# A change to a kernel

A Trainium2 kernel in raw Bass. Each change is traced through the code before it is run; then its result is given, and at the end why.

## The inputs

From the reference program:

~~~python
D_MODEL = 1024
BATCH = 1
SEQ = 128
DEPTH = 1
DEC_BATCH = 1
DEC_SEQ = 256
PAST_LEN = 128
GRID_W = 64
N_HEADS_A = 8
HEAD_DIM_A = 64
D_ATT = N_HEADS_A * HEAD_DIM_A
KH_MAX = 8
KW = 16
Q_BLOCK = 128
D_RNN = 512
N_RG_BLOCKS = 8
RG_BLOCK = D_RNN // N_RG_BLOCKS
CONV_W = 4
CONV_PAD = (2, 1)
RG_C = 8.0
N_EXPERTS = 64
TOP_K = 8
N_GROUPS = 8
TOPK_GROUP = 4
D_EXPERT = 256
D_SHARED = 256
ROUTED_SCALE = 2.5
N_MOD = 6
EPS = 1e-6
NEG = -1e30
D_IN = 3 * D_ATT + 2 * D_RNN + 2 * D_MODEL
SPLITS = (D_ATT, 2 * D_ATT, 3 * D_ATT, 3 * D_ATT + D_RNN, 3 * D_ATT + 2 * D_RNN, 3 * D_ATT + 2 * D_RNN + D_MODEL)
kernel_name = "hybrid_natten_rglru_moe_diffusion_step"
~~~

The reference program's inputs, by name, type and shape:

~~~text
x_prompt: float32 [1, 128, 1024]
x_sample: float32 [1, 256, 1024]
cache_k: float32 [1, 1, 128, 8, 64]
cache_v: float32 [1, 1, 128, 8, 64]
state_h_fwd: float32 [1, 1, 512]
state_h_bwd: float32 [1, 1, 512]
c: float32 [1, 1024]
c_ctx: float32 [1024]
norm1_g: float32 [1, 1024]
norm2_g: float32 [1, 1024]
final_g: float32 [1024]
w_ada: float32 [1, 1024, 6144]
b_ada: float32 [1, 6144]
w_in: float32 [1, 1024, 4608]
rpb: float32 [1, 8, 15, 31]
conv_w: float32 [1, 4, 512]
conv_b: float32 [1, 512]
rg_wa: float32 [1, 2, 8, 64, 64]
rg_ba: float32 [1, 2, 512]
rg_wx: float32 [1, 2, 8, 64, 64]
rg_bx: float32 [1, 2, 512]
rg_lam: float32 [1, 2, 512]
w_pa: float32 [1, 512, 1024]
w_pb: float32 [1, 512, 1024]
w_out: float32 [1, 1024, 1024]
w_router: float32 [1, 1024, 64]
b_router: float32 [1, 64]
w_gate_e: float32 [1, 64, 1024, 256]
w_up_e: float32 [1, 64, 1024, 256]
w_down_e: float32 [1, 64, 256, 1024]
w_gate_s: float32 [1, 1024, 256]
w_up_s: float32 [1, 1024, 256]
w_down_s: float32 [1, 256, 1024]
~~~

## The kernel

This version passes the check below. Parts that the changes do not touch are left out, as marked.

~~~python
from contextlib import ExitStack
import concourse.bass as bass
from concourse import mybir
F32 = mybir.dt.float32
BF16 = mybir.dt.bfloat16
I32 = mybir.dt.int32
F32R = mybir.dt.float32r
ALU = mybir.AluOpType
ACT = mybir.ActivationFunctionType
AX = mybir.AxisListType.X
P = 128
D = 1024
KD = D // P
# ... lines 14 to 18 left out
GW = 64
KH, KW = 8, 16
DRNN = 512
CT = DRNN // P
NE, TOPK, NG = 64, 8, 8
GE = NE // NG
# ... lines 25 to 29 left out
CAP = P
HALF = P // 2
# ... lines 32 to 44 left out
NSIDE, NLATE = 2 * FIRST_BLK, 2 * LATER_BLK
# ... lines 46 to 57 left out
LOWEST = -3.0e38
CH = 256
# ... lines 60 to 66 stand in the diff
                norm1_g, norm2_g, final_g, w_ada, b_ada, w_in, rpb, conv_w, conv_b,
                rg_wa, rg_ba, rg_wx, rg_bx, rg_lam, w_pa, w_pb, w_out,
# ... lines 69 to 71 left out
    with ctx:
        KB = 1024
        arena = ctx.enter_context(nc.sbuf_tensor("arena", [P, 207 * 256 + 200], F32))
        base = 16512
        def at(name, shape, kb, dt=F32):
            return nc.alloc_sbuf_tensor_at(name, shape, dt, offset=int(base + kb * KB))
        def sem(name):
            return ctx.enter_context(nc.semaphore(name))
        bank = [ctx.enter_context(nc.psum_tensor(f"bank{i}", [P, 512], F32)) for i in range(8)]
        x_sb = at("x_sb", [P, TT, D], 0)
        gate_ffn = at("gate_ffn", [P, 2, D], 24)
# ... lines 83 to 85 left out
        def little(name, shape, dt=F32, size=4):
            n = 1
            for s in shape[1:]:
                n *= s
            t = at(name, shape, place[0], dt)
            place[0] += ((n * size + 31) // 32 * 32) / KB
            assert place[0] <= limit[0], name
            return t
# ... lines 94 to 101 stand in the diff
        g2_sb = little("g2_sb", [P, KD])
        mod_t = little("mod_t", [P, 6, KD, 2])
# ... lines 104 to 131 left out
        EX = 44
        SLOTS, HIGHS = 4, 2
        chunk_raw = ([at(f"chunk_raw{i}", [P, 2048], EX + 8 * i) for i in range(SLOTS)]
# ... lines 135 to 159 left out
        gate_mix = at("gate_mix", [P, 2, D], 12)
# ... lines 161 to 167 left out
        oa_t = at("oa_t", [P, 4, NTOK], EX + 147.5)
        oa_lo = at("oa_lo", [P, 4, NTOK], EX + 147.5, F32R)
# ... lines 170 to 177 stand in the diff
        col_mask = at("col_mask", [P, GW], 22.5)
        xg = [at(f"xg{i}", [P, D], 12 + 4 * i) for i in range(2)]
# ... lines 180 to 239 left out
        fill = little("fill", [P, NSIDE])
        seq_expert = at("seq_expert", [1, NSEQ], EX + 162.5, I32)
        ffn = [at(f"ffn{t}", [P, D], EX + 4 * t) for t in range(TT)]
        squared = [at(f"squared{t}", [P, D], EX + 24 + 4 * t) for t in range(TT)]
        place_r = at("place_r", [P, NTOK], EX + 112, F32R)
        tok_no = at("tok_no", [P, NTOK], EX + 113.5)
        y_hi = at("y_hi", [P, D], EX + 116, F32R)
        y_lo = at("y_lo", [P, D], EX + 120, F32R)
# ... lines 248 to 253 stand in the diff
        chunks = [("ada", i) for i in range(8)] + [("in", j) for j in in_order[:4]] + pair(0) + [("in", j) for j in in_order[4:6]]
        for j in range(1, 8):
# ... lines 256 to 258 left out
        slot, ring_next = [], 2
        for kind, i in chunks:
# ... lines 261 to 266 left out
        number = {c: n for n, c in enumerate(chunks)}
        project_of = [(j, m) for j in in_order for m in range({4: 1, 5: TT}.get(j, 2))]
        VALUE_BANK = (2, 3, 1)
        through = {j: n + 1 for n, (j, m) in enumerate(project_of)}
        NPROJ, FIRST_G = len(project_of), through[5]
        used = [{"ada": ("ada_mm", i + 1), "in": ("w_mm", through.get(i, 0) if kind == "in" else 0),
                 "pa": ("merge_mm", 8 * i + 4), "pb": ("merge_mm", 8 * i + 8), "out": ("out_mm", 3 * (i + 1))}[kind] for kind, i in chunks]
        splits = [n for n, (kind, i) in enumerate(chunks) if kind != "ada" and (kind, i) != ("in", in_order[0])]
        split_no = {n: j for j, n in enumerate(splits)}
        arrival, so_far = [], [0] * (SLOTS + 2)
        for n, (kind, i) in enumerate(chunks):
            so_far[slot[n]] += 16
# ... lines 279 to 297 stand in the diff
        gu_ready = [sem(f"gu_ready{i}") for i in range(RING)]
        dn_ready = [sem(f"dn_ready{i}") for i in range(RING)]
# ... lines 300 to 302 left out
            def go(ins):
                count[0] += 1
                ins.then_inc(s, 1)
                eng.wait_ge(s, count[0])
# ... lines 307 to 330 left out
        def sides_at(u, first):
            cut = WIDE if kind_of(u, first) == "M" else HALF
# ... lines 333 to 335 left out
        def col_of(u, first):
# ... lines 337 to 345 stand in the diff
        assert EPG % RING == 0
# ... lines 347 to 385 left out
        def _(sp):
            def load_weights(n):
                kind, i = chunks[n]
                dst, loaded = chunk_raw[slot[n]], chunk_loaded[slot[n]]
                if before_in_slot[n] is not None:
# ... lines 391 to 405 stand in the diff
                                 w_in[0].rearrange("(p k) n -> p k n", k=KD)[:, 4 * (i - 4):4 * (i - 4) + 4, at_c:at_c + DATT]).then_inc(loaded, 16)
                elif kind == "in":
                    sp.dma_start(by_k, w_in[0].rearrange("(p k) n -> p k n", k=KD)[:, :, cols]).then_inc(loaded, 16)
                elif kind in ("pa", "pb"):
                    w = w_pa if kind == "pa" else w_pb
                    sp.dma_start(dst[:, :].rearrange("p (k n) -> p k n", k=4),
                                 w[0].rearrange("(k p) n -> p k n", p=P)[:, :, 512 * i:512 * i + 512]).then_inc(loaded, 16)
                else:
                    at_k, at_c = 4 * (i % 2), 512 * (i // 2)
                    sp.dma_start(dst[:, :].rearrange("p (k n) -> p k n", k=4),
                                 w_out[0].rearrange("(k p) n -> p k n", p=P)[:, at_k:at_k + 4, at_c:at_c + 512]).then_inc(loaded, 16)
# ... lines 417 to 485 left out
        def _(pool):
            go = link(pool, S["pool_step"])
            go(pool.memset(ident[:, :], 0.0))
            pool.affine_select(out=ident[:, :], in_=ident[:, :], compare_op=ALU.not_equal, fill=1.0, base=0,
                               pattern=[[-1, P]], channel_multiplier=1).then_inc(S["ident_made"], 1)
# ... lines 491 to 502 left out
            for r in range(2):
                rows = slice(GW * r, GW * r + GW)
                low = col_mask[rows, 0:GW - KW]
                go(pool.affine_select(out=low, in_=low, compare_op=ALU.is_ge, fill=-BIG, base=KW // 2,
                                      pattern=[[1, GW - KW]], channel_multiplier=-1))
                high = col_mask[rows, KW:GW]
                ins = pool.affine_select(out=high, in_=high, compare_op=ALU.is_ge, fill=-BIG, base=KW // 2 - 1 - KW,
                                         pattern=[[-1, GW - KW]], channel_multiplier=1)
                ins.then_inc(S["mask_made"], 1)
            pool.wait_ge(S["mask_made"], 2)
            pool.memset(xr_pad[:, :, 0:2], 0.0).then_inc(S["zero_filled"], 1)
            pool.memset(xr_pad[:, :, NCTX + 2:LAT0 + 2], 0.0).then_inc(S["zero_filled"], 1)
            pool.memset(xr_pad[:, :, RC + 2:RC + 3], 0.0).then_inc(S["zero_filled"], 1)
            pool.wait_ge(S["consts"], 3)
            for t in range(TT):
# ... lines 518 to 530 stand in the diff
                pool.dma_start(vec_rows[at_row:at_row + n, :], ap.rearrange("a (t p) -> (a t) p", p=P)).then_inc(S["vec_loaded"], 16)
                at_row += n
            pool.wait_ge(S["rpb_loaded"], 7 * 16)
            go(pool.tensor_copy(rpb_rep[:, :, :], rpb_pad[:, :].unsqueeze(1).to_broadcast([7 * H, 8, P])))
            pool.wait_ge(S["zero_filled"], 3)
# ... lines 536 to 549 left out
            for kind, sides in enumerate((1, 2)):
                for back in range(2):
                    by_place = rank_of[:, 2 * kind + back, :].rearrange("p (h a e j) -> p h a e j", h=2, a=2, j=4)
                    step, behind = (-sides if back else sides), (2 if kind and back else 1)
                    for h in range(2):
# ... lines 555 to 558 left out
                            go(count(at_h[:, 0, 0:7, j], [[step, 7]], start + 7 * sides * j))
# ... lines 560 to 573 stand in the diff
            for back in range(2):
# ... lines 575 to 581 left out
            go(pool.affine_select(out=order_f[:, :], in_=order_f[:, :], compare_op=ALU.is_gt, fill=0.0, base=0,
                                  pattern=[[1, P]], channel_multiplier=-1))
            go(pool.affine_select(out=order_f[:, :], in_=order_f[:, :], compare_op=ALU.not_equal, fill=MARK, base=0,
                                  pattern=[[-1, P]], channel_multiplier=1))
            pool.tensor_copy(order_b[:, :], order_f[:, :]).then_inc(S["tables_made"], 1)
# ... lines 587 to 594 left out
            pool.tensor_tensor(key_col_bias[:, :], key_col_bias[:, :], fixed_col[:, :], ALU.add).then_inc(S["tables_made"], 1)
# ... lines 596 to 618 left out
            caps(shift[:, :], float).then_inc(S["tables_made"], 1)
# ... lines 620 to 662 left out
        def _(act):
# ... lines 664 to 667 left out
            act.dma_start(b_t[:, :, :], b_ada[0].rearrange("(i p k) -> p i k", i=6, k=KD)).then_inc(S["cond_loaded"], 16)
            def squares(n, junk, signal):
                for t in range(TT):
                    if n == 0:
                        act.wait_ge(rows_loaded[t], 16)
                    else:
                        act.wait_ge(S["out_done"], TT + t + 1)
                    act.activation(junk[:, t, :], x_sb[:, t, :], ACT.Square,
                                   accum_out=sumsq[:, n, t:t + 1]).then_inc(signal, 1)
            squares(0, xhat, S["squares_summed"])
# ... lines 678 to 686 stand in the diff
                for k in range(4 * half, 4 * half + 4):
                    ins = act.activation(h_t[:, k, 0:P], bank[k // 4][:, (k % 4) * P:(k % 4 + 1) * P], ACT.Identity,
                                         scale=scale1[:, k, 0:1], bias=mod_t[:, 0, k, 0:1])
                ins.then_inc(S["h_ctx"], 1)
            for half in range(2):
# ... lines 692 to 694 left out
                act.activation(h_hi[:, ks, :], h_t[:, ks, :], ACT.Copy).then_inc(S["h_high"], 1)
# ... lines 696 to 702 left out
            def evacuate(n):
# ... lines 704 to 707 left out
                    act.sem_inc(S["w_evac"], 1)
# ... lines 709 to 725 left out
                else:
                    ins = act.activation(gb[:, 2 * (j - 14) + m, :], src[:, 0:NTOK], ACT.Tanh, scale=0.5)
                ins.then_inc(S["w_evac"], 1)
            def split_after(i):
                split_high(act, number[("in", in_order[i + 2])])
            def grow(n, dst, by):
# ... lines 732 to 742 stand in the diff
            for n in range(4, 6):
                evacuate(n)
            split_after(2)
            act.wait_ge(S["decay_ready"], 1)
            for n in range(16):
                kind, d, t = n // 8, n // CT % 2, n % CT
                act.wait_ge(S["gates_mm"], n + 1)
# ... lines 750 to 779 left out
            act.wait_ge(S["ckt_mm"], 1)
            act.activation(ck_t[:, :, :].rearrange("p m s -> p (m s)"), bank[0][:, :], ACT.Copy).then_inc(S["ckt_evac"], 1)
            act.wait_ge(S["kn_mm"], 1)
            act.activation(k_new[:, :], bank[1][:, :], ACT.Copy).then_inc(S["kn_evac"], 1)
            evacuate(16)
            split_after(8)
# ... lines 786 to 792 stand in the diff
            act.dma_start(new_k[0, 0].rearrange("s h d -> s (h d)"), k_new[:, :]).then_inc(S["kv_stored"], 16)
            act.dma_start(new_v[0, 0].rearrange("s h d -> s (h d)"), v_sb[:, 0, :]).then_inc(S["kv_stored"], 16)
# ... lines 795 to 844 left out
            act.activation(h_last_rows[:, :], bank[6][0:8, 0:P], ACT.Copy).then_inc(S["hl_copied"], 1)
# ... lines 846 to 848 left out
            act.wait_ge(S["merge_done"], KD)
            act.dma_start(final_g_sb[:, :], final_g.rearrange("(a n) -> a n", a=1).to_broadcast([P, D])).then_inc(S["late_loaded"], 16)
            act.dma_start(router_b[:, :], b_router[0:1, :].to_broadcast([P, NE])).then_inc(S["late_loaded"], 16)
            act.dma_start(w_router_sb[:, :, :], w_router[0].rearrange("(p k) n -> p k n", k=KD)).then_inc(S["router_loaded"], 16)
# ... lines 853 to 859 stand in the diff
                               accum_out=sumsq[:, 1, t:t + 1]).then_inc(S["squares_summed"], 1)
            act.wait_ge(S["scale2_ready"], 1)
            for t in range(TT):
# ... lines 863 to 867 left out
                ins.then_inc(S["h2_act"], 1)
# ... lines 869 to 901 left out
            def rows_out(i, col, done, outs=(5, 6)):
                act.wait_ge(S["dn_half"], i + 1)
                act.wait_ge(S["idx_ready"], i + 1)
                for half in range(2):
                    if half:
                        act.wait_ge(S["dn_used"], done)
                    act.activation(y_hi[:, half * 512:half * 512 + 512], bank[outs[half]][:, :], ACT.Copy,
                                   scale=slot_gate[:, col:col + 1]).then_inc(S["y_ready" if half else "y_half"], 1)
            def block_turn(b, first, last=False):
                for u in range(BPG0 if first else BPG):
# ... lines 912 to 921 left out
                    if first and u == 1:
# ... lines 923 to 930 stand in the diff
                shared_out(n)
# ... lines 932 to 936 left out
            for t in range(TT):
                act.wait_ge(S["x2_ready"], t + 1)
# ... lines 939 to 945 left out
        def _(pe):
# ... lines 947 to 954 left out
            pe.wait_ge(S["ident_made"], 1)
            for t in range(TT):
                pe.wait_ge(S["xhat1"], t + 1)
                for k in range(KD):
                    dst = bank[k // 4][:, (k % 4) * P:(k % 4 + 1) * P] if t == 0 else \
# ... lines 960 to 1009 stand in the diff
                j, m = project_of[n]
                if n >= 2 and ks[0] == 0:
                    pe.wait_ge(S["w_evac"], n - 1)
                out = bank[2 + n % 2]
                if j == in_order[0]:
                    c = number[("in", j)]
                    if n == 0:
                        pe.wait_ge(chunk_loaded[slot[c]], arrival[c])
# ... lines 1018 to 1035 left out
                else:
# ... lines 1037 to 1039 left out
                    for k in ks:
                        mm = three_products(out[:, 0:NTOK], [a[:, k * CH + m * P:k * CH + (m + 1) * P] for a in w],
# ... lines 1042 to 1050 stand in the diff
                kind, d, t = n // 8, n // CT % 2, n % CT
                if n >= 4:
                    pe.wait_ge(S["gates_tanh"], n - 3)
                pe.matmul(bank[(0, 1, 4, 5)[n % 4]][:, 0:RC], block_w[:, d, kind, t, :], xc[:, t, :],
# ... lines 1055 to 1075 stand in the diff
                mm = pe.transpose(bank[0][:, m * P:(m + 1) * P], ck_raw[:, m * P:(m + 1) * P], ident[:, :])
            mm.then_inc(S["ckt_mm"], 1)
            pe.wait_ge(S["w_evac"], 16)
            for m in range(4):
# ... lines 1080 to 1096 stand in the diff
                    pe.wait_ge(S["exp_done"], 2 * s)
                of = lambda e: q_t[half_rows(e), q, t * P:(t + 1) * P]
# ... lines 1099 to 1308 left out
            def gate_up(u, b, first):
# ... lines 1310 to 1312 left out
                for k in range(KD):
                    for x in experts:
                        wide = gu[slot_of(x, first)][:, :].rearrange("p (g k n) -> p g k n", g=2, n=FE)
                        for at_x in tiles_of(x, u, first):
                            cols = slice(k * CAP + at_x.start, k * CAP + at_x.stop)
# ... lines 1318 to 1321 left out
            def down(u, b, first, outs=(bank[5], bank[6])):
# ... lines 1323 to 1329 left out
                for half in range(2):
                    for k in range(2):
                        for x in experts:
                            wc = slice(k * D + 512 * half, k * D + 512 * half + 512)
                            for at_x in tiles_of(x, u, first):
                                cols = slice(k * CAP + at_x.start, k * CAP + at_x.stop)
# ... lines 1336 to 1364 left out
            def place_ending(b):
# ... lines 1366 to 1393 left out
                for t, half, out in outs[0:3]:
                    product(out, t, y_lo, half, stop=True, matrix=place_end[1]).then_inc(S["place_mm"], 1)
                pe.wait_ge(S["y_low"], 2 * i + 4)
                for t, half, out in outs[3:6]:
                    product(out, t, y_lo, half, stop=True, matrix=place_end[1]).then_inc(S["place_mm"], 1)
            def block_turn(b, first, last=False):
                for u in range(BPG0 if first else BPG):
                    i = block_no(b, u, first)
                    after_place = not first or u >= 2
                    pe.wait_ge(S["x_first"], i + 1)
# ... lines 1404 to 1416 stand in the diff
                        down(u - 1, b, first)
                    elif not first:
                        down(BPG - 1, b - 1, False)
                    pe.wait_ge(S["act_ready"], i + 1)
                    for k in range(2):
                        mm = pe.transpose(bank[4][:, k * P:(k + 1) * P], act_sb[:, k:FE:2], ident[:, :])
                    mm.then_inc(S["at_mm"], 1)
# ... lines 1424 to 1437 stand in the diff
                    place_ending(b)
# ... lines 1439 to 1455 left out
        def _(dve):
            go = link(dve, S["dve_step"])
            CW, CB, BA, BX, LAM, H0 = 0, 16, 20, 28, 36, 44
            def normalise(n, t, dst, signal):
                dve.tensor_scalar(dst[:, t, :], x_sb[:, t, :], rstd[:, n, t:t + 1], None, ALU.mult).then_inc(signal, 1)
# ... lines 1461 to 1485 stand in the diff
            dve.wait_ge(S["xt1"], TT)
            for k in range(KD):
                ins = dve.tensor_scalar(h_t[:, k, P:NTOK], bank[2 + k // 2][:, (k % 2) * 2 * P:(k % 2 + 1) * 2 * P],
                                        scale1[:, k, 1:2], mod_t[:, 0, k, 1:2], ALU.mult, ALU.add)
# ... lines 1490 to 1496 left out
            dve.tensor_copy(vec_t[:, :], bank[7][:, 0:NVEC]).then_inc(S["vec_copied"], 1)
# ... lines 1498 to 1514 left out
            go(dve.scalar_tensor_tensor(softplus[:, :], neg_lam[:, :], 0.0, softplus[:, :], ALU.max, ALU.add))
            go(dve.tensor_scalar(decay2[:, :], softplus[:, :], -RG_C, None, ALU.mult))
            dve.tensor_scalar(decay[:, :], softplus[:, :], -RG_C / 2, None, ALU.mult).then_inc(S["decay_ready"], 1)
            for t in range(CT):
# ... lines 1519 to 1537 stand in the diff
                go(dve.tensor_tensor(gate_e[:, d, :, :], gate_e[:, d, :, :], gate_i[:, d, :, :], ALU.mult))
            def scan(d):
                dve.wait_ge(S["a_done"], 8)
                for t in range(CT):
                    for lo, hi, init in ((0, NCTX, 0.0), (LAT0, RC, vec_t[:, H0 + CT * d + t:H0 + CT * d + t + 1])):
# ... lines 1543 to 1554 stand in the diff
            dve.wait_ge(S["gelu_done"], 1)
            for lo, hi, at_tok in ((0, NCTX, 0), (LAT0, RC, NCTX)):
                dst = ob_t[:, :, at_tok:at_tok + hi - lo]
# ... lines 1558 to 1566 stand in the diff
                if s:
# ... lines 1568 to 1599 left out
                    dve.tensor_tensor(ob_lo[:, :, :], ob_t[:, :, :], ob_hi[:, :, :].bitcast(F32), ALU.subtract).then_inc(S["ob_split"], 1)
# ... lines 1601 to 1603 left out
                    dve.tensor_tensor(oa_lo[:, q, :], oa_t[:, q, :], oa_hi[:, q, :].bitcast(F32), ALU.subtract).then_inc(S["oa_ready"], 1)
# ... lines 1605 to 1618 left out
                    dve.scalar_tensor_tensor(g, g, 1.0, bank[m][:, 0:NTOK], ALU.add, ALU.mult).then_inc(S["merge_gated"], 1)
# ... lines 1620 to 1623 left out
                    dve.scalar_tensor_tensor(g, g, 1.0, bank[4 + m][:, 0:NTOK], ALU.add, ALU.mult).then_inc(S["merge_gated"], 1)
                    dve.wait_ge(S["merge_gated"], 8 * i + m + 5)
                    at_m = 4 * i + m
                    dve.tensor_tensor(merged[:, at_m, :], ga[:, at_m, :], gb[:, at_m, :], ALU.add).then_inc(S["merge_done"], 1)
# ... lines 1628 to 1633 left out
            def scale_rows(t):
                cond = int(t > 0)
                dve.wait_ge(S["xt2"], 2 * t + 1)
                for k in range(4):
                    ins = dve.tensor_scalar(h2_t[:, k, t * P:(t + 1) * P], bank[4 + 2 * t % 4][:, k * P:(k + 1) * P],
                                            scale2[:, k, cond:cond + 1], mod_t[:, 3, k, cond:cond + 1], ALU.mult, ALU.add)
                ins.then_inc(S["h2_ready"], 1)
# ... lines 1641 to 1647 stand in the diff
                cols = slice(512 * half, 512 * half + 512)
                dve.wait_ge(S["out_mm"], TT * (2 * half + 1) + t + 1)
                go(dve.tensor_tensor(gated[:, n % 2, :], bank[t if half == 0 else (3, 0, 1)[t]][:, :], gate_mix[:, int(t > 0), cols], ALU.mult))
                dve.tensor_tensor(x_sb[:, t, cols], x_sb[:, t, cols], gated[:, n % 2, :], ALU.add).then_inc(S["out_done"], 1)
                if n == TT - 1:
                    split_low(dve, number[("out", 3)])
                    dve.wait_ge(S["mod_copied"], 4)
# ... lines 1655 to 1681 left out
            spread = lambda ap: ap.rearrange("p t g -> p (t g)").unsqueeze(2).to_broadcast([P, TT * NG, GE])
# ... lines 1683 to 1711 left out
            def select(i, u, first=False):
                kind, at_u = kind_of(u, first), onehot[u % 2]
# ... lines 1714 to 1784 left out
                dve.tensor_copy(x_t[:, 512:1024], bank[1][:, :]).then_inc(S["x_second"], 1)
# ... lines 1786 to 1831 left out
            def block_turn(b, first, last=False):
                for u in range(BPG0 if first else BPG):
# ... lines 1834 to 1842 left out
                    dve.tensor_tensor(act_sb[:, :], silu_sb[:, :], bank[2 + u % 2][:, FE:2 * FE],
                                      ALU.mult).then_inc(S["act_ready"], 1)
                    if not ending:
                        x_copy(i + 1)
# ... lines 1847 to 1853 stand in the diff
                    dve.wait_ge(S["at_mm"], i + 1)
                    dve.tensor_copy(a_t[:, :], bank[4][:, 0:FE]).then_inc(S["a_ready"], 1)
# ... lines 1856 to 1865 left out
                if last:
                    for half in range(2):
                        place_low(i, col_of(BPG - 1, False), half, (3, 7))
# ... lines 1869 to 1875 stand in the diff
            def matrix_into(dst, col):
                dve.tensor_scalar(dst[:, :], tok_no[:, :], slot_val[:, col:col + 1], float(EMPTY),
                                  ALU.subtract, ALU.is_equal).then_inc(S["place_made"], 1)
# ... lines 1879 to 1882 left out
            def place_low(i, col, half, outs=(5, 6)):
                cols = slice(512 * half, 512 * half + 512)
                dve.wait_ge(S["y_ready" if half else "y_half"], i + 1)
                dve.scalar_tensor_tensor(y_lo[:, cols], bank[outs[half]][:, :], slot_gate[:, col:col + 1],
                                         y_hi[:, cols].bitcast(F32), ALU.mult, ALU.subtract).then_inc(S["y_low"], 1)
            def place_sums(i, u, lo, hi):
                for n, (t, half, out) in list(enumerate(place_outs(u)))[lo:hi]:
                    cols = slice(512 * half, 512 * half + 512)
                    dve.wait_ge(S["place_mm"], 6 * i + (n + 1))
                    dve.tensor_tensor(ffn_acc[t][:, cols], ffn_acc[t][:, cols], out[:, :], ALU.add).then_inc(S["place_out"], 1)
# ... lines 1893 to 1900 left out
                    dve.tensor_tensor(x_sb[:, t, :], x_sb[:, t, :], ffn[t][:, :], ALU.add).then_inc(S["x2_ready"], 1)
# ... lines 1902 to 1932 left out
~~~

## The check

Each version is built for the chip and then run in the instruction-level simulator with its race detector on. The run must end, and the outputs must be finite and agree with the reference within bounds. A version can fail by a data race, a semaphore race, a deadlock, NaN or inf, wrong values, a read of memory that it has not written, or a refusal by the build. The simulator fills memory that was never written with NaN and refuses most reads of bytes that still belong to an earlier tile.

## Change 1, to the kernel above

~~~diff
--- before.py
+++ after.py
@@ -60,7 +60,8 @@
 QW = 32
 NQ = P // QW
 MODS = (0, 1, 3, 4, 2, 5)
-NADA = 4 * len(MODS)
+NMOD = len(MODS) // 2
+NADA = KD * NMOD
 NPAIR = H // 2
 NSTEP = 3 * NPAIR
 def hybrid_step(nc, x_prompt, x_sample, cache_k, cache_v, state_f, state_b, c, c_ctx,
@@ -94,8 +95,6 @@
         ident = little("ident", [P, P])
         cond_raw = little("cond_raw", [P, 2, KD])
         cond_t = little("cond_t", [P, KD, QW])
-        pick = little("pick", [P, 2, P])
-        fold = little("fold", [P, 2])
         fold_junk = little("fold_junk", [P, 1])
         b_t = little("b_t", [P, 6, KD])
         g1_sb = little("g1_sb", [P, KD])
@@ -170,8 +169,9 @@
         ob_lo = at("ob_lo", [P, CT, NTOK], EX + 141.4375, F32R)
         oa_hi = at("oa_hi", [P, 4, NTOK], EX + 105.125, F32R)
         ob_hi = at("ob_hi", [P, CT, NTOK], EX + 111.25, F32R)
-        m_late = at("m_late", [P, D], 28)
-        m_row = [at(f"m_row{i}", [P, D], EX + 155.5 + 4 * i) for i in range(2)]
+        m_row = [at(f"m_row{i}", [P, 512], EX + 155.5 + 2 * i) for i in range(2)]
+        gate_rows = at("gate_rows", [P, 512], EX + 159.5)
+        bias_rows = at("bias_rows", [P, 512], EX + 161.5)
         block_w = at("block_w", [P, 2, 2, CT, P], 12)
         k_new = at("k_new", [P, DATT], 20)
         rpb_pad = at("rpb_pad", [7 * H, P], 22)
@@ -248,6 +248,7 @@
         place_end = [place_r, at("place_end", [P, NTOK], 16, F32R)]
         ffn_acc = [at(f"ffn_acc{t}", [P, D], EX + 48 + 4 * t) for t in range(TT)]
         rpb_dram = nc.dram_tensor("rpb_dram", (7 * H, GW * P), F32, kind="Internal").ap()
+        gate_dram = nc.dram_tensor("gate_dram", (2, 2 * D), F32, kind="Internal").ap()
         h2_dram = nc.dram_tensor("h2_dram", (NTOK, D), F32, kind="Internal").ap()
         in_order = (6, 7, 0, 1, 8, 9, 2, 3, 4, 5) + tuple(range(10, 18))
         pair = lambda j: [("ada", 8 + 2 * j), ("ada", 9 + 2 * j)]
@@ -279,19 +280,19 @@
             arrival.append(so_far[slot[n]])
         S = {n: sem(n) for n in """cond_loaded vec_loaded cache_loaded bias_loaded block_loaded
             late_loaded router_loaded rpb_loaded
-            pool_step ident_made pick_made zero_filled consts mask_made tables_made
+            pool_step ident_made zero_filled consts mask_made tables_made
             squares_summed rstd_made norm_made xhat1 xt1 xhat2 xt2
             cond_silu chunk_high chunk_ready ada_mm ada_row m_spread mod_copied h_ctx h_made h_high h_ready scale1_ready vec_mm vec_copied soft_step
-            decay_ready w_mm w_evac ckt_mm ckt_evac kn_mm kn_evac kv_stored rpb_stored row_biased
+            decay_ready w_mm w_evac ckt_mm ckt_evac kn_mm kn_evac kv_stored rpb_stored row_biased gate_stored mix_loaded ffn_gate_loaded
             s_mm max_ready exp_done p_ready pt_mm pt_evac o_mm o_evac
             conv_done gates_mm gates_tanh e2_done e2_capped root_done a_done gelu_done ob_ready
             hl_ready hl_mm hl_copied hl_stored
-            oa_high ob_high oa_ready ob_split merged_high merged_ready h2_act merge_mm merge_gated merge_done bc_mm bc_evac out_mm out_done h2_ready h2r_mm h2r_evac h2_stored
+            oa_high ob_high oa_ready ob_split merged_high merged_ready h2_act merge_mm merge_gated merge_done out_mm out_done h2_ready h2r_mm h2r_evac h2_stored
             scale2_ready router_mm score_done chosen_ready rank_mm passes_ready tables_ready
             gates_made sides_mm sides_evac picks_made sorted_mm gu_used dn_used
             sh_mm sh_silu sh_act sh_at_mm sh_at shd_mm shd_evac shared_loaded shared_dn_loaded early_mm
             dve_step pool_turn sp_turn num_step onehot_ready idx_mm idx_ready xgt_mm x_first x_second silu_done act_ready
-            at_mm a_ready y_ready x2_ready y_done out_stored late_row dn_half y_half y_low place_made place_mm place_out""".split()}
+            at_mm a_ready y_ready x2_ready y_done out_stored dn_half y_half y_low place_made place_mm place_out""".split()}
         chunk_loaded = [sem(f"chunk_loaded{i}") for i in range(SLOTS + 2)]
         gathered = [sem(f"gathered{i}") for i in range(2)]
         rows_loaded = [sem(f"rows_loaded{t}") for t in range(TT)]
@@ -337,9 +338,6 @@
             return (u - AHEAD) % UN if first else u % UN
         SHARED_BANK = (2, 3, 5)
         SHARED_OUT = (6, 3, 5)
-        SPREAD_TURN = 0
-        def spread_bank(n):
-            return bank[(2 + (SPREAD_TURN + 1) % 2, 0, 1, 4)[n]]
         FIRST_LOADS = [turns[True][u][0] for u in range(FIXED)]
         SLOT0 = [(0, 3, 1, 4, 2)[x % RING] for x in range(EPG0)]
         SLOT = [(0, 3, 1, 4, 2)[(EPG0 + x) % RING] for x in range(EPG)]
@@ -391,15 +389,10 @@
                     sp.wait_ge(S[used[before_in_slot[n]][0]], used[before_in_slot[n]][1])
                 cols = slice(i * CH, (i + 1) * CH)
                 by_k = dst[:, :].rearrange("p (k n) -> p k n", k=KD)
-                if kind == "ada" and i < 8:
-                    a, c = divmod(i, 4)
-                    sp.dma_start(dst[:, :].rearrange("p (k n) -> p k n", k=2),
-                                 w_ada[0].rearrange("(p k) n -> p k n", k=KD)[:, 2 * c:2 * c + 2, D * MODS[a]:D * MODS[a] + D]).then_inc(loaded, 16)
-                elif kind == "ada":
-                    a, h, r = i // 4, i // 2 % 2, i % 2
-                    at_c = D * MODS[a] + 512 * h
-                    sp.dma_start(dst[:, :].rearrange("p (k n) -> p k n", k=NQ),
-                                 w_ada[0].rearrange("(p k) n -> p k n", k=KD)[:, NQ * r:NQ * r + NQ, at_c:at_c + 512]).then_inc(loaded, 16)
+                if kind == "ada":
+                    m, k = MODS[2 * (i // KD):2 * (i // KD) + 2], i % KD
+                    sp.dma_start(dst[:, :].rearrange("p (m n) -> p m n", m=2),
+                                 w_ada[0].rearrange("(p k) (m n) -> p k m n", k=KD, n=D)[:, k, m[0]:m[1] + 1:m[1] - m[0], :]).then_inc(loaded, 16)
                 elif kind == "in" and i in (4, 5):
                     at_c = 2 * DATT
                     sp.dma_start(dst[:, :].rearrange("p (k n) -> p k n", k=4),
@@ -518,13 +511,7 @@
                 pool.wait_ge(S["squares_summed"], t + 1)
                 go(pool.tensor_scalar(rstd[:, 0, t:t + 1], sumsq[:, 0, t:t + 1], 1.0 / D, EPS, ALU.mult, ALU.add))
                 pool.tensor_tensor(rstd[:, 0, t:t + 1], rstd[:, 0, t:t + 1], minus_half[:, 0:1], ALU.pow).then_inc(S["rstd_made"], 1)
-            go(pool.memset(fold[:, :], 0.0))
-            for q in range(NQ):
-                go(pool.affine_select(out=fold[:, :], in_=fold[:, :], compare_op=ALU.not_equal, fill=1.0, base=-QW * q,
-                                      pattern=[[-1, 2]], channel_multiplier=1))
-            go(pool.affine_select(out=fold[:, :], in_=fold[:, :], compare_op=ALU.not_equal, fill=1.0, base=-2,
-                                  pattern=[[0, 2]], channel_multiplier=1))
-            pool.tensor_copy(pick[:, :, :], fold[:, :].unsqueeze(2).to_broadcast([P, 2, P])).then_inc(S["pick_made"], 1)
+            pool.memset(bias_rows[:, :], 0.0).then_inc(S["zero_filled"], 1)
             at_row = 0
             for ap, n in ((conv_w[0], 16), (conv_b, 4), (rg_ba[0], 8), (rg_bx[0], 8), (rg_lam[0], 8),
                           (state_f[0], 4), (state_b[0], 4)):
@@ -560,14 +547,21 @@
                         go(count(at_h[:, :, 7, :], [[32 * sides, 2], [8 * sides, 4]], 7 * (behind + 1) * sides + n))
                         for j in range(4 - behind, 4):
                             go(pool.memset(at_h[:, 1, 7, j:j + 1], float((HALF - 4 + j) * sides + n)))
-            for a in range(4, 6):
-                pool.wait_ge(S["ada_row"], 2 * a + 2)
-                if a == 5:
-                    pool.wait_ge(S["row_biased"], 16)
-                pool.dma_start(m_row[a % 2][2:3, :], b_ada[0:1, D * MODS[a]:D * MODS[a] + D]).then_inc(S["row_biased"], 16)
+            pool.wait_ge(S["zero_filled"], 7)
+            for n, m in enumerate(MODS[4:]):
+                for c in range(2):
+                    pool.dma_start(bias_rows[HALF * n + c:HALF * n + HALF:QW, :],
+                                   b_ada[0:1, D * m:D * m + D].rearrange("a (h n) -> (a h) n", h=2)).then_inc(S["row_biased"], 16)
+            pool.wait_ge(S["ada_row"], NMOD)
+            for c in range(2):
+                pool.dma_start(gate_dram[c:c + 1, :].rearrange("a (q n) -> (a q) n", q=NQ), gate_rows[c:P:QW, :]).then_inc(S["gate_stored"], 16)
+            pool.wait_ge(S["gate_stored"], 32)
+            pool.wait_ge(S["gates_mm"], 16)
+            def spread_rows(dst, n, loaded):
+                pool.dma_start(dst[:, :, :], gate_dram[:, D * n:D * n + D].unsqueeze(0).to_broadcast([P, 2, D])).then_inc(loaded, 16)
+            spread_rows(gate_mix, 0, S["mix_loaded"])
             pool.wait_ge(S["w_mm"], NPROJ)
-            pool.wait_ge(S["row_biased"], 32)
-            pool.tensor_copy(m_late[:, :], m_row[1][:, :]).then_inc(S["late_row"], 1)
+            spread_rows(gate_ffn, 1, S["ffn_gate_loaded"])
             pool.wait_ge(S["merge_done"], KD)
             pool.wait_ge(S["merge_mm"], 2 * KD)
             pool.memset(ones_b[:, :], 1.0).then_inc(S["tables_made"], 1)
@@ -678,9 +672,6 @@
             act.wait_ge(S["cond_loaded"], 80)
             act.wait_ge(S["zero_filled"], 1)
             act.activation(cond_t[:, :, 0:2].rearrange("p k c -> p c k"), cond_raw[:, :, :], ACT.Silu).then_inc(S["cond_silu"], 1)
-            for a in range(2):
-                act.wait_ge(S["ada_mm"], 4 * a + 4)
-                act.activation(m_row[a % 2][:, 512:1024], bank[7][:, :], ACT.Copy).then_inc(S["ada_row"], 1)
             act.wait_ge(S["scale1_ready"], 1)
             act.wait_ge(S["xt1"], TT)
             for half in range(2):
@@ -732,11 +723,6 @@
                 for t in range(CT * (n % 2), CT * (n % 2) + CT):
                     act.activation(dst[:, t // CT, t % CT, :], gate_r[:, t // CT, t % CT, :], ACT.Exp, scale=by[:, t:t + 1],
                                    bias=by[:, t:t + 1]).then_inc(S["e2_done" if dst is gate_e else "a_done"], 1)
-            def spread_copy(i, dst, scale):
-                for n in range(4):
-                    act.wait_ge(S["bc_mm"], 8 if i and n == 2 else 4 * i + n + 1)
-                    act.activation(dst[:, n // 2, 512 * (n % 2):512 * (n % 2) + 512], (spread_bank(n) if i else bank[4 + n % 2])[:, :],
-                                   ACT.Copy, scale=scale).then_inc(S["bc_evac"], 1)
             for n in range(4):
                 evacuate(n)
             split_after(1)
@@ -786,7 +772,6 @@
             for n in range(17, 20):
                 evacuate(n)
             split_after(9)
-            spread_copy(0, gate_mix, 0.5)
             act.activation(fold_junk[:, :], quarter[:, 0:1], ACT.Exp)
             act.wait_ge(S["kn_evac"], 1)
             act.wait_ge(S["w_evac"], FIRST_G)
@@ -853,7 +838,7 @@
             for n in range(number[("out", 2)], number[("out", 3)] + 1):
                 split_high(act, n)
             act.activation(fold_junk[:, :], quarter[:, 0:1], ACT.Sigmoid)
-            act.wait_ge(S["late_row"], 1)
+            act.wait_ge(S["gate_stored"], 32)
             for t in range(TT):
                 act.wait_ge(S["out_done"], TT + t + 1)
                 act.activation(xhat2[:, t, :], x_sb[:, t, :], ACT.Square, scale=D ** -0.5,
@@ -923,8 +908,6 @@
                         act.wait_ge(S["num_step"], 6)
                     if not (first and u == 0):
                         rows_out(i - 1, col_of(u - 1, first), experts[0] if first else b * EPG + (EXPERTS_AHEAD + experts[0]))
-                    if first and u == SPREAD_TURN:
-                        spread_copy(1, gate_ffn, 1.0)
             x_copy(0)
             shared_silu(2)
             for n in range(2 * TT):
@@ -960,50 +943,31 @@
                         bank[2 + k // 2][:, (k % 2) * 2 * P + (t - 1) * P:(k % 2) * 2 * P + t * P]
                     mm = pe.transpose(dst, xhat[:, t, k:D:KD], ident[:, :])
                 mm.then_inc(S["xt1"], 1)
-            def modulate(a, h):
-                for r in range(2):
-                    n = number[("ada", 4 * a + 2 * h + r)]
-                    pe.wait_ge(chunk_loaded[slot[n]], arrival[n])
-                    if n == 0:
-                        pe.wait_ge(S["cond_silu"], 1)
-                    if r == 0 and a:
-                        if a < 5:
-                            pe.wait_ge(S["mod_copied"], a)
-                        else:
-                            pe.wait_ge(S["ada_row"], 2 * a - 1 + h)
-                        if a == 2:
-                            pe.wait_ge(S["vec_copied"], 1)
-                    for q in range(NQ):
-                        mm = pe.matmul(bank[6 + h][q * QW:(q + 1) * QW, :], cond_t[:, r * NQ + q, :],
-                                       chunk_raw[slot[n]][:, q * 512:q * 512 + 512], start=(r == 0), stop=(r == 1))
-                    mm.then_inc(S["ada_mm"], 1)
-            def turn_rows(a):
-                pe.wait_ge(S["ada_row"], 2 * a + 2)
-                for k in range(KD):
-                    mm = pe.transpose(bank[6 + k // 4][:, (k % 4) * P:(k % 4 + 1) * P], m_row[a % 2][:, k:D:KD], ident[:, :])
+            def modulate(i):
+                n, (m, k) = number[("ada", i)], divmod(i, KD)
+                pe.wait_ge(chunk_loaded[slot[n]], arrival[n])
+                if i == 0:
+                    pe.wait_ge(S["cond_silu"], 1)
+                elif i == KD:
+                    pe.wait_ge(S["mod_copied"], 2)
+                for q in range(NQ):
+                    cols = chunk_raw[slot[n]][:, q // 2 * D:q // 2 * D + D]
+                    if m < 2:
+                        mm = pe.matmul(bank[6][q * QW:(q + 1) * QW, :].rearrange("p (k n) -> p k n", k=4), cond_t[:, k, :],
+                                       cols.rearrange("p (n k) -> p k n", k=KD)[:, 4 * (q % 2):4 * (q % 2) + 4, :],
+                                       start=(k == 0), stop=(k == KD - 1))
+                    else:
+                        mm = pe.matmul(bank[7][q * QW:(q + 1) * QW, :], cond_t[:, k, :],
+                                       cols[:, 512 * (q % 2):512 * (q % 2) + 512], start=(k == 0), stop=(k == KD - 1))
+                mm.then_inc(S["ada_mm"], 1)
+            def turn_rows(m):
+                pe.wait_ge(S["ada_row"], m + 1)
+                for j in range(4):
+                    mm = pe.transpose(bank[6][:, j * P:(j + 1) * P], m_row[m][:, j * P:(j + 1) * P], ident[:, :])
                 mm.then_inc(S["m_spread"], 1)
-            def spread(n, out, row):
-                pe.matmul(out[:, :], pick[:, n // 2, :], row[:, 512 * (n % 2):512 * (n % 2) + 512],
-                          start=True, stop=True).then_inc(S["bc_mm"], 1)
-            def modulate_first(a):
-                for c in range(4):
-                    n = number[("ada", 4 * a + c)]
-                    pe.wait_ge(chunk_loaded[slot[n]], arrival[n])
-                    if n == 0:
-                        pe.wait_ge(S["cond_silu"], 1)
-                    if c == 0 and a:
-                        pe.wait_ge(S["mod_copied"], a)
-                    for h in range(2):
-                        for j in range(2):
-                            q = 2 * ((c + h) % 2) + j
-                            at_w = j * D + 512 * h
-                            mm = pe.matmul(bank[6 + h][q * QW:(q + 1) * QW, :], cond_t[:, 2 * c + j, :],
-                                           chunk_raw[slot[n]][:, at_w:at_w + 512], start=(c < 2), stop=(c >= 2))
-                    mm.then_inc(S["ada_mm"], 1)
-            for a in range(2):
-                modulate_first(a)
-                turn_rows(a)
-            pe.wait_ge(S["mod_copied"], 2)
+            for i in range(KD):
+                modulate(i)
+            turn_rows(0)
             pe.wait_ge(S["vec_loaded"], 7 * 16)
             pe.transpose(bank[7][:, 0:NVEC], vec_rows[:, :], ident[0:NVEC, 0:NVEC]).then_inc(S["vec_mm"], 1)
             def project(n, ks=range(KD)):
@@ -1042,9 +1006,12 @@
                                             [a[:, k, :] for a in (h_hi, h_lo)], k == 0, k == KD - 1)
                 if k == KD - 1:
                     mm.then_inc(S["w_mm"], 1)
+            def later(j):
+                for i in (KD + 2 * j, KD + 2 * j + 1):
+                    modulate(i)
             for n in range(6):
                 project(n)
-            modulate(2, 0)
+            later(0)
             pe.wait_ge(S["block_loaded"], 8 * 16)
             pe.wait_ge(S["conv_done"], 1)
             for n in range(16):
@@ -1055,21 +1022,20 @@
                           start=True, stop=True).then_inc(S["gates_mm"], 1)
             project(6)
             project(7)
-            modulate(2, 1)
+            later(1)
             project(8)
-            turn_rows(2)
             project(9)
-            modulate(3, 0)
+            later(2)
             project(10)
             project(11)
-            modulate(3, 1)
+            later(3)
             project(12)
-            turn_rows(3)
+            turn_rows(1)
             project(13)
-            modulate(4, 0)
+            later(4)
             project(14)
             project(15)
-            modulate(4, 1)
+            later(5)
             pe.wait_ge(S["gates_tanh"], 16)
             pe.wait_ge(S["cache_loaded"], 32)
             for m in range(4):
@@ -1080,17 +1046,11 @@
                 mm = pe.transpose(bank[1][:, m * P:(m + 1) * P], k_t[:, m, 0:NCTX], ident[:, :])
             mm.then_inc(S["kn_mm"], 1)
             project(16)
-            modulate(5, 0)
+            later(6)
             for n in range(17, 20):
                 project(n)
-            modulate(5, 1)
-            pe.wait_ge(S["pick_made"], 1)
-            pe.wait_ge(S["row_biased"], 16)
-            for n in range(4):
-                if n >= 2:
-                    pe.wait_ge(S["bc_evac"], n - 1)
-                spread(n, bank[4 + n % 2], m_row[0])
-            pe.wait_ge(S["ada_row"], NADA // 2)
+            later(7)
+            pe.wait_ge(S["ada_row"], NMOD)
             def scores(s):
                 q, t = unit(s)
                 if s:
@@ -1404,13 +1364,9 @@
                     pe.wait_ge(S["x_second"], i + 1)
                     if after_place:
                         pe.wait_ge(S["place_out"], 6 * i - 11)
-                    if first and u == SPREAD_TURN + 1:
-                        pe.wait_ge(S["bc_evac"], 5)
                     gate_up(u, b, first)
                     if after_place:
                         pe.wait_ge(S["place_out"], 6 * i - 6)
-                    if first and u == SPREAD_TURN + 1:
-                        pe.wait_ge(S["bc_evac"], 8)
                     if not last or u + 1 < BPG:
                         turn_tokens(i + 1, u + 1, first)
                     if u:
@@ -1424,14 +1380,8 @@
                     if not last or u + 3 < BPG:
                         pe.wait_ge(S["idx_ready"], i + 3)
                         block_rows(i + 3, u + 3)
-                    if first and u == SPREAD_TURN:
+                    if first and u == 0:
                         pe.wait_ge(S["shd_evac"], 2 * TT)
-                        pe.wait_ge(S["late_row"], 1)
-                        pe.wait_ge(S["x_first"], i + 2)
-                        pe.wait_ge(S["x_second"], i + 2)
-                        pe.wait_ge(S["a_ready"], i + 1)
-                        for n in range(4):
-                            spread(n, spread_bank(n), m_late)
                     if not (first and u == 0) and not (last and u == BPG - 1):
                         place(i - 1, u)
                 if last:
@@ -1461,25 +1411,29 @@
             for t in range(TT):
                 dve.wait_ge(S["rstd_made"], t + 1)
                 normalise(0, t, xhat, S["xhat1"])
-            def row(a, h):
-                dve.wait_ge(S["ada_mm"], 4 * a + 2 * h + 2)
-                dve.tensor_copy(m_row[a % 2][:, 512 * h:512 * h + 512], bank[6 + h][:, :]).then_inc(S["ada_row"], 1)
-            def mod_sum(a):
-                at_mod = mod_t[:, MODS[a], :, :]
-                dve.wait_ge(S["m_spread"], a + 1)
-                for half in range(2):
-                    go(dve.tensor_reduce(at_mod[:, 4 * half:4 * half + 4, :],
-                                         bank[6 + half][:, :].rearrange("p (k q c) -> p k c q", k=4, q=NQ)[:, :, 0:2, :], AX, ALU.add))
-                dve.tensor_tensor(at_mod, at_mod, b_t[:, MODS[a], :].unsqueeze(2).to_broadcast([P, KD, 2]),
-                                  ALU.add).then_inc(S["mod_copied"], 1)
+            def modulations(m):
+                dve.wait_ge(S["m_spread"], m + 1)
+                by_half = bank[6][:, :].rearrange("p (j a h c) -> p a h j c", j=4, a=2, h=2)
+                for a in range(2):
+                    i = MODS[2 * m + a]
+                    dve.tensor_tensor(mod_t[:, i, :, :].rearrange("p (h j) c -> p h j c", h=2), by_half[:, a, :, :, 0:2],
+                                      b_t[:, i, :].rearrange("p (h j) -> p h j", h=2).unsqueeze(3).to_broadcast([P, 2, 4, 2]),
+                                      ALU.add).then_inc(S["mod_copied"], 1)
+            def later_row():
+                dve.wait_ge(S["ada_mm"], 2 * KD)
+                dve.tensor_copy(m_row[1][:, :], bank[6][:, :]).then_inc(S["ada_row"], 1)
+            def gates_in_rows():
+                dve.wait_ge(S["ada_mm"], NADA)
+                dve.wait_ge(S["row_biased"], 64)
+                go(dve.tensor_tensor(gate_rows[:, :], bank[7][:, :], bias_rows[:, :], ALU.add))
+                dve.tensor_scalar(gate_rows[0:HALF, :], gate_rows[0:HALF, :], 0.5, None, ALU.mult).then_inc(S["ada_row"], 1)
             def scales(dst, i, g):
                 go(dve.scalar_tensor_tensor(dst[:, :, :], mod_t[:, i, :, :], 1.0,
                                             g[:, :].unsqueeze(2).to_broadcast([P, KD, 2]), ALU.add, ALU.mult))
             dve.wait_ge(S["cond_loaded"], 80)
-            for a in range(2):
-                dve.wait_ge(S["ada_mm"], 4 * a + 4)
-                row(a, 0)
-                mod_sum(a)
+            dve.wait_ge(S["ada_mm"], KD)
+            dve.tensor_copy(m_row[0][:, :], bank[6][:, :]).then_inc(S["ada_row"], 1)
+            modulations(0)
             dve.wait_ge(S["mod_copied"], 2)
             scales(scale1, 1, g1_sb)
             dve.engine_nop().then_inc(S["scale1_ready"], 1)
@@ -1519,19 +1473,15 @@
                 convolve(t)
             dve.engine_nop().then_inc(S["conv_done"], 1)
             low(3)
-            row(2, 0)
             low(4)
             dve.wait_ge(S["gates_tanh"], 16)
             for d in range(2):
                 go(dve.scalar_tensor_tensor(gate_i[:, d, :, :], gate_i[:, d, :, :], 1.0, xc[:, :, :], ALU.add, ALU.mult))
-            row(2, 1)
             low(5)
-            mod_sum(2)
             dve.wait_ge(S["e2_done"], 8)
             dve.tensor_scalar(gate_e[:, :, :, :], gate_e[:, :, :, :], 1.0, None, ALU.min).then_inc(S["e2_capped"], 1)
-            row(3, 0)
             low(6)
-            row(3, 1)
+            later_row()
             low(7)
             dve.wait_ge(S["root_done"], 1)
             for d in range(2):
@@ -1543,12 +1493,10 @@
                         cut = slice(lo, hi) if d == 0 else slice(hi - 1, lo - 1 if lo else None, -1)
                         go(dve.tensor_tensor_scan(gate_i[:, d, t, cut], gate_r[:, d, t, cut], gate_e[:, d, t, cut],
                                                   init, ALU.mult, ALU.add))
-            mod_sum(3)
+            modulations(1)
             scan(0)
-            row(4, 0)
             low(8)
             scan(1)
-            row(4, 1)
             low(9)
             go(dve.tensor_copy(h_last[:, 0:CT], gate_i[:, 0, :, NCTX - 1]))
             dve.tensor_copy(h_last[:, CT:2 * CT], gate_i[:, 1, :, 0]).then_inc(S["hl_ready"], 1)
@@ -1558,9 +1506,8 @@
                 go(dve.tensor_tensor(dst, gate_i[:, 0, :, lo:hi], gate_i[:, 1, :, lo:hi], ALU.add))
                 go(dve.tensor_tensor(dst, dst, yg[:, :, at_tok:at_tok + hi - lo], ALU.mult))
             dve.engine_nop().then_inc(S["ob_ready"], 1)
-            row(5, 0)
             low(10)
-            row(5, 1)
+            gates_in_rows()
             low(11)
             split_next = 12
             for s in range(NSTEP + 1):
@@ -1641,7 +1588,7 @@
             def normalise2(t):
                 dve.wait_ge(S["rstd_made"], TT + t + 1)
                 normalise(1, t, xhat2, S["xhat2"])
-            dve.wait_ge(S["bc_evac"], 4)
+            dve.wait_ge(S["mix_loaded"], 16)
             split_low(dve, number[("out", 2)])
             for n in range(2 * TT):
                 half, t = divmod(n, TT)
@@ -1847,7 +1794,7 @@
                     placing = not (first and u == 0)
                     if placing:
                         if first and u == 1:
-                            dve.wait_ge(S["zero_filled"], 7)
+                            dve.wait_ge(S["zero_filled"], 8)
                         if not ending:
                             place_matrix(u - 1, first)
                         place_low(i - 1, col_of(u - 1, first), 0)
@@ -1869,7 +1816,7 @@
                     ending_sums(i)
             def sums_in(i):
                 dve.wait_ge(S["place_out"], 6 * i - 6)
-                dve.wait_ge(S["bc_evac"], 8)
+                dve.wait_ge(S["ffn_gate_loaded"], 16)
                 for t in range(TT):
                     go(dve.tensor_tensor(ffn_acc[t][:, :], ffn_acc[t][:, :], gate_ffn[:, int(t > 0), :], ALU.mult))
                     go(dve.tensor_tensor(x_sb[:, t, :], x_sb[:, t, :], ffn_acc[t][:, :], ALU.add))
~~~

### Trace

1. Hunks in diff order.
 - Constants: `NMOD`=3, `NADA`=24 (as before).
 - `pick` and `fold` go from the `little` area.
 - `m_late` goes; `m_row[0..1]`, `gate_rows` and `bias_rows` are [P,512].
 - `gate_dram` is added, and the semaphore list changes.
 - `spread_bank` goes.
 - SP loads each ada chunk as one k and two modulations.
 - Pool: `bias_rows` memset, four bias DMAs, two stores to `gate_dram`, two broadcast loads.
 - ACT: the row copies and both `spread_copy` calls go; a wait becomes `gate_stored` 32.
 - PE: new `modulate`, `turn_rows`, `later`; spreads and their waits go.
 - DVE: `modulations`, `later_row`, `gates_in_rows`; waits on `mix_loaded`, `ffn_gate_loaded`, and `zero_filled` 8.

2. Space. With EX=44 the rows start at 199.5, 201.5, 203.5 and 205.5 KiB and end at 207.5. The two old rows covered 199.5 to 207.5. The extent is identical, and `little` only shrinks.

3. Does the chunk load fit, with the right columns? For i=0 `m`=(0,1), slice 0:2:1; for i=8 (3,4), slice 3:5:1; for i=16..23 (2,5), slice 2:6:3 gives 2 and 5. Each is 2x1024 elements, and a chunk holds 2048. Row p of column block k is feature p*8+k, paired with `cond_t[:, k, :]`. One `ada_mm` increment per chunk keeps `("ada_mm", i + 1)` valid.

4. Does the accumulation survive `has_written`? `start=(k == 0)` is issued once for each q, at partitions 0, 32, 64, 96. The Trainium skill's PSUM page limits the clear to the bank and the quadrants written, so q=1's start leaves q=0 alone. Within one quadrant k=0..7 are in order, stop at k=7. Bank 6 serves i=0..15 and bank 7 serves 16..23.

5. Is the bank 6 layout undone correctly? For m<2, the row is 32q+c, and column j*128+n holds modulation q//2, feature 8n+4(q%2)+j. Transposing block j gives partition n, column j*128+32q+c. `p (j a h c)` with a=q//2, h=q%2 reads exactly that; k=4h+j matches `(h j)` in `mod_t` and `b_t`. First element: j=a=h=c=0 is feature 8p. Last: column 3*128+96+1 is a=1, k=7, c=1. Three free dims remain in the PSUM input, within the three 3-D patterns of this instruction. Only one tensor input is PSUM. This closes.

6. Bank 6 hazards. `turn_rows(0)` waits `ada_row` 1, raised by the DVE copy of bank 6. i=8 waits `mod_copied` 2, both readers of the transposes. `turn_rows(1)` waits `ada_row` 2, which `later_row` raises after `ada_mm` 16. The later reuse in attention follows `ada_row` 3, which DVE raises after `modulations(1)` in its FIFO. Closed.

7. Bank 7: the old `vec_copied` wait is gone. Can i=16 overwrite the transposed vectors before DVE reads them? i=16 is in `later(4)`, after `turn_rows(1)`, which waits `ada_row` 2. DVE's `later_row` sits after the `vec_t` copy. So the copy precedes the overwrite. The vector transpose itself has no earlier bank 7 content to wait for, since ada 0..7 now use bank 6.

8. Gate rows. Bank 7 row 32q+c is modulation (2,5)[q//2], half q%2. The bias DMA for n=0,c=1 targets rows 1 and 33; n=1,c=1 targets 65 and 97, with source halves 0 and 1. The rows that no bias DMA targets are the memset zeros, and the unused columns of `cond_t` were read by the old matmuls as well, so bank 7 is written in full. Rows 0..63 get 0.5, the factor of the old `gate_mix` copy. `go` separates the add from the in-place multiply.

9. DRAM round trip. `gate_rows[c:P:QW]` is four rows of 512, matching a `gate_dram` row of 2048 viewed as 4x512; the partition step is in dim 0. Pool waits `gate_stored` 32 = 2x16 before reading. `[:, 0:1024]` and `[:, 1024:2048]` are gates 2 and 5, broadcast to [P,2,D]. Issue order alone would not suffice under the DMA page of the Trainium skill, but the full semaphore count is present.

10. Destination hazards. `gate_mix` (12 to 20 KiB) lies on `block_w`; the wait for `gates_mm` 16 covers all its matmuls. `gate_ffn` (24 to 32) is loaded after `w_mm` NPROJ, the wait that earlier protected the `m_late` write at 28 to 32. What sits at 24 to 28 until then is in omitted lines. No printed line puts another tensor there. Consumers wait `mix_loaded` 16 and `ffn_gate_loaded` 16, each fed by one DMA.

11. Does Pool's `zero_filled` wait for 7 hang? Printed increments before it are three for `xr_pad` and one for `bias_rows`; others are in omitted lines, since ACT waits for 1 on `cond_t` and Pool waits for 3. The final count moves from 7 to 8, so one increment after this point fits the arithmetic; the omitted lines decide. The printed lines do not contradict it.

12. Cycles? DVE's `gates_in_rows` waits `row_biased` 64 (4x16), issued by Pool before it waits `ada_row` 3. `ada_mm` 24 comes from PE `later(7)`, before PE's own `ada_row` wait. DVE waited for `ada_mm` 24 at this same place before. The pair order of chunks matches `later(j)`: 8+2j, 9+2j. No cycle is visible.

13. Removed waits. ACT's Square once waited `late_row` to protect the row area; `gate_stored` 32 now covers the DMA reads of `gate_rows`, and `ada_row` 3 covers `bias_rows` and both `m_row` reads before it. In the FFN, PE's waits on `x_first` i+2, `a_ready` and `bc_evac` guarded the spread banks alone. Turn 1 waits again for `x_first` and `x_second` at its head. The new bias memset is earlier than the old first write of 205.5 to 207.5; early owners are not printed.

14. Forecast: no fault follows from the printed lines. The riskiest new access is the early `gate_ffn` DMA, closed by `pool.wait_ge(S["w_mm"], NPROJ)`; next is the `zero_filled` count of 7. The version should pass, with hang or race as the residual risk.

Verdict before the run: it passes the check (chance of passing: 82 in 100).

### Result

The version passed the check.

## Why change 1 passed

A near version failed with a data race:

~~~text
PsumBankConflict: PSUM bank conflict (core 0): Activation READ(bank6) and the earlier DVE READ(bank6) both use PSUM bank 6, partitions 0-31, and nothing orders them: the earlier instruction is DVE instruction #4 and engine Activation is only synchronized with DVE instructions through #3.
Prior Instruction I-7032 : DVE TensorCopy wait:S[ada_mm]>=8 out=[dt.float32@m_row0_135_set:[[512, 128], [1, 256]]] in=[dt.float32@bank6_set:[[512, 128], [1, 256]]]  update:S[ada_row]++1
[cut]
~~~

From that version to this one (the hunks that bear on the fault; 5 others are left out):

~~~diff
--- before.py
+++ after.py
@@ -673,6 +673,4 @@
             act.wait_ge(S["zero_filled"], 1)
             act.activation(cond_t[:, :, 0:2].rearrange("p k c -> p c k"), cond_raw[:, :, :], ACT.Silu).then_inc(S["cond_silu"], 1)
-            act.wait_ge(S["ada_mm"], KD)
-            act.activation(m_row[0][:, 256:512], bank[6][:, 256:512], ACT.Copy).then_inc(S["ada_row"], 1)
             act.wait_ge(S["scale1_ready"], 1)
             act.wait_ge(S["xt1"], TT)
@@ -964,5 +962,5 @@
                 mm.then_inc(S["ada_mm"], 1)
             def turn_rows(m):
-                pe.wait_ge(S["ada_row"], m + 2)
+                pe.wait_ge(S["ada_row"], m + 1)
                 for j in range(4):
                     mm = pe.transpose(bank[6][:, j * P:(j + 1) * P], m_row[m][:, j * P:(j + 1) * P], ident[:, :])
@@ -1435,5 +1433,5 @@
             dve.wait_ge(S["cond_loaded"], 80)
             dve.wait_ge(S["ada_mm"], KD)
-            dve.tensor_copy(m_row[0][:, 0:256], bank[6][:, 0:256]).then_inc(S["ada_row"], 1)
+            dve.tensor_copy(m_row[0][:, :], bank[6][:, :]).then_inc(S["ada_row"], 1)
             modulations(0)
             dve.wait_ge(S["mod_copied"], 2)
~~~

The easiest place to break is the first evacuation of bank 6 after the eight `modulate` calls. Here one engine reads the whole bank: DVE waits `ada_mm` at `KD` and runs `dve.tensor_copy(m_row[0][:, :], bank[6][:, :])`. PE's `turn_rows(0)` overwrites the bank only after `ada_row` reaches `m + 1` = 1. The next matmul group, i=8, waits for `mod_copied` 2, raised by the two DVE ops that read the transposes.

The near version split that copy. DVE took columns 0:256 (I-7032, `wait:S[ada_mm]>=8`) and Activation took `bank[6][:, 256:512]` behind the same wait, with nothing between the two. `turn_rows` then waited for `m + 2`, which orders PE behind both readers but not the readers against each other. The message names exactly that pair: Activation READ and DVE READ of bank 6, partitions 0-31.

The deciding rule stands in the message and in the Trainium skill's PSUM page: two engines may not use one bank and quadrant unordered, reads against reads and disjoint columns included. That page measured ScalarE-read against VectorE-read as a `PSUM_COLLISION` on trn2, so the near version would likely harm a chip run; this one was not run on a chip. Giving the copy to DVE alone removes the pair.

The trace in hindsight. The forecast was right. Step 6 decided most of it: it followed bank 6 from the DVE copy through `turn_rows(0)` to i=8 with the right counts, `ada_row` 1 and `mod_copied` 2. It did not test whether ACT reads bank 6 beside DVE, the risk the near version shows. The pass settles, for the simulator, the doubts left in steps 10, 11 and 13: what lies at 24 to 28 KiB, the `zero_filled` count of 7, and the early owners of 205.5 to 207.5 KiB. All three rested on left-out lines, as did step 13's claim that `late_row` protected the row area, since the place of `xhat2` is not printed.

To carry over. When a change moves or splits the evacuation of a PSUM bank, list every engine that reads it behind the same semaphore value. Two readers of one bank and quadrant on different engines need an order between them even at disjoint columns; a consumer that waits for both does not supply it.
